# A change to a kernel

A Trainium2 kernel in Tile. Each change is traced through the code before it is run; then its result is given, and at the end why.

## The inputs

From the reference program:

~~~python
D_MODEL = 1024
BATCH = 1
SEQ = 256
DEPTH = 2
HEAD_DIM = 64
N_HEADS = 4
BRANCH_WIDTH = N_HEADS * HEAD_DIM
N_BRANCHES = 4
Q_BLOCK = 128
RMS_EPS = 1e-6
DSW_PATTERNS = ((128, 1), (512, 4), (2048, 16))
MLA_Q_RANK = 192
MLA_KV_RANK = 128
MLA_NOPE_DIM = 64
MLA_ROPE_DIM = 32
MLA_V_DIM = 64
ROPE_THETA = 10000.0
NSA_CMP_BLOCK = 32
NSA_CMP_STRIDE = 16
NSA_CMP_HIDDEN = 128
NSA_SEL_BLOCK = 64
NSA_TOP_N = 16
NSA_WINDOW = 512
NSA_KV_DIM = 64
NSA_FORCE_SCORE = 1e9
N_ALIBI_HEADS = 8
D_IN = sum(w for _, w in IN_SPLITS)
N_MIXERS = 2
N_ATTN_LAYERS = (DEPTH + 1) // 2
N_RWKV_LAYERS = DEPTH // 2
DA_HEADS = 8
DA_HEAD_DIM = D_MODEL // (2 * DA_HEADS)
DA_QBLOCK = 128
RMS_EPS_2 = 1e-5
RW_HEAD = 64
RW_HEADS = D_MODEL // RW_HEAD
RW_DECAY_LORA = max(32, int(round(1.8 * D_MODEL ** 0.5 / 32)) * 32)
RW_AAA_LORA = max(32, int(round(1.8 * D_MODEL ** 0.5 / 32)) * 32)
RW_MV_LORA = max(32, int(round(1.3 * D_MODEL ** 0.5 / 32)) * 32)
RW_GN_EPS = 64e-5
MOE_GROUPS = 4
def setup_inputs(seed=0):
    out = dict(first_inputs(seed))
    for name, value in second_inputs(seed + 1).items():
        if name != "x":
            out[name + "_2"] = value
    return out
def setup_inputs(seed=0):
    import zlib
    import numpy as np
    out = dict(_drawn_inputs(seed))
    spreads = {}
    factors = {'mla_q_norm': 7.563,
     'mla_kv_norm': 4.418,
     'nsa_b1': 8.0,
     'nsa_b2': 6.786,
     'b_merge': 8.0,
     'attn_subln_g_2': 6.259,
     'rw_w1_2': 8.0,
     'rw_w2_2': 8.0,
     'rw_a0_2': 5.66,
     'rw_k_k_2': 8.0,
     'rw_k_a_2': 7.034,
     'rw_lnx_g_2': 22.492,
     'rw_lnx_b_2': 24.318,
     'moe_rg_b_2': 8.0,
     'moe_re_b_2': 8.0}
    for name, (base, spread) in spreads.items():
        noise = np.random.default_rng([zlib.crc32(name.encode()), seed]).standard_normal(out[name].shape)
        drawn = base * np.exp(spread * noise) if base else spread * noise
        out[name] = __import__('jax').numpy.asarray(drawn.astype(out[name].dtype))
    for name, factor in factors.items():
        out[name] = (out[name] * factor).astype(out[name].dtype)
    return out
~~~

## The kernel

This version passes the check below. Parts that the changes do not touch are left out, as marked.

~~~python
import math
from contextlib import ExitStack
import numpy as np
import concourse.bass as bass
import concourse.tile as tile
from concourse import mybir
F32 = mybir.dt.float32
F32R = mybir.dt.float32r
I32 = mybir.dt.int32
AF = mybir.ActivationFunctionType
OP = mybir.AluOpType
AX = mybir.AxisListType
PSUM = bass.MemoryType.PSUM
D = 1024
# ... lines 15 to 33 left out
NAMES1 = ("aq", "ak", "cqs", "small", "cv", "av", "ga", "gb", "cq", "c4", "w1k", "w1v", "gc", *_mg(0),
          "dq", "dk", "dv", "gd", *_mg(1), *_mg(2), *_mg(3), *_four("wo"))
NAMES_A = ["q0", "k0", "v0", "v1", "q1", "k1", "q2", "k2", "v2", "v3", "q3", "k3", *_four("wo")]
NAMES_R = ("lw0", "lw1", *_four("v"), *_four("r"), "lg2", *_four("k"), *_four("wo"))
BASE_A = 2 * len(NAMES1)
BASE_R = BASE_A + len(NAMES_A)
def _block1_layer(inp, l):
# ... lines 41 to 47 left out
    unit = lambda *n: _kn(cat(*n)).reshape(128, 2048)
# ... lines 49 to 55 left out
    ch = {
        "aq": unit("a_q"), "ak": unit("a_k"), "cqs": unit("b_cq", "c_g", "b_kpe", z(D, 20)), "small": small,
        "cv": unit("c_vs", "c_vw", "b_ckv"), "av": unit("a_v"), "ga": unit("a_gate"), "gb": unit("b_gate"),
        "cq": unit("c_q"), "c4": unit("c_kc", "c_vc", "c_ks", "c_kw"), "gc": unit("c_gate"),
        "dq": unit("d_q"), "dk": unit("d_k"), "dv": unit("d_v"), "gd": unit("d_gate"),
    }
    for i in range(2):
        ch["w1" + "kv"[i]] = inp["nsa_w1"][l, i].reshape(16, 128, 128).transpose(1, 0, 2).reshape(128, 2048)
    for i in range(4):
        ch[f"br{i}"] = _kn(inp["w_branch"][l, i]).reshape(128, 2048)
        for j in range(4):
            ch[f"mg{i}{j}"] = un(inp["w_merge"][l, i], j)
        ch[f"wo{i}"] = un(inp["w_out"][l], i)
    ch = [ch[n] for n in NAMES1]
    vec = z(128, NV1)
    def put(name, a):
        vec[:a.shape[0], V1[name]:V1[name] + a.shape[1]] = a
    put("g", _col(inp["norm_g"][l]))
    put("bm", _col(inp["b_merge"][l].reshape(-1)))
    qn = inp["mla_q_norm"][l]
    put("qn", qn[:128, None])
    vec[:64, V1["qn"] + 1] = qn[128:]
    put("kvn", inp["mla_kv_norm"][l][:, None])
    put("b1", np.ascontiguousarray(inp["nsa_b1"][l].T))
    b2 = inp["nsa_b2"][l]
# ... lines 81 to 87 stand in the diff
DBG = None
def _tables():
    t = np.arange(S)
    slopes = (2.0 ** (-8.0 * (np.arange(8) + 1) / 8)).astype(np.float32)
    p = np.arange(128)[:, None]
    d = p + 128 - np.arange(256)[None, :]
    blocks, off = [], 0
    def add(name, a):
        nonlocal off
        a = np.ascontiguousarray(a, np.float32).reshape(128, -1)
        C1[name] = (off, a.shape[1])
        blocks.append(a)
        off += a.shape[1]
    add("ident", np.eye(128))
    causal = np.where(d >= 0, 0.0, NEG)
    m = (d <= 128) * 1.0 + (d % 4 == 0) + (d % 16 == 0)
    ok = (d >= 0) & (m > 0)
    lm = np.log(np.where(ok, m, 1.0))
    for h in range(4):
        add(f"a{h}", np.where(ok, slopes[0::2][h] * d - lm, NEG))
    for h in range(4):
# ... lines 109 to 131 left out
ROWS = ("fng", "ln1_g0", "ln1_b0", "ln2_g0", "ln2_b0", "ln1_g1", "ln1_b1", "ln2_g1", "ln2_b1", "lnx_g", "lnx_b")
def _rwkv_layer(inp):
# ... lines 134 to 138 left out
    lw = np.concatenate([fl(g("w1")), fl(g("a1")), np.concatenate([g("w2"), g("a2")], axis=0), fl(g("g1")),
                         z(128, 768)], axis=1)
    ch = {"lw0": lw[:, :2048], "lw1": lw[:, 2048:],
          "lg2": np.concatenate([g2[:128], np.concatenate([g2[128:], z(96, D)])], axis=1)}
# ... lines 143 to 150 left out
def _tables3():
    blocks, off = [], 0
    def add(name, a):
# ... lines 154 to 156 left out
        blocks.append(a)
        off += a.shape[1]
    s, t = np.arange(128)[:, None] % 64, np.arange(64)[None, :]
    same = np.arange(128)[:, None] // 64 == np.arange(128)[None] // 64
# ... lines 161 to 176 left out
def _attn_layer(inp):
# ... lines 178 to 180 left out
    ws = {"q": w[:, :D], "k": w[:, D:2 * D], "v": w[:, 2 * D:]}
# ... lines 182 to 189 left out
def _tables2():
    blocks, off = [], 0
    def add(name, a):
# ... lines 193 to 195 left out
        blocks.append(a)
# ... lines 197 to 199 left out
    add("slot", np.broadcast_to(c - SHIFT, (128, 128)))
# ... lines 201 to 212 left out
def layout(inp):
# ... lines 214 to 216 left out
    for l in range(2):
        ch, vec = _block1_layer(inp, l)
        wd += ch
        v1.append(vec)
# ... lines 221 to 227 left out
    rows = {"fng": inp["final_norm_g"]}
    for l in range(2):
        for n in ("ln1_g", "ln1_b", "ln2_g", "ln2_b"):
            rows[f"{n}{l}"] = inp[n + "_2"][l]
    rows["lnx_g"], rows["lnx_b"] = inp["rw_lnx_g_2"][0], inp["rw_lnx_b_2"][0]
    for i, n in enumerate(COLS):
        vec2[:, 96 + 8 * i:104 + 8 * i] = _col(rows[n])
    out["rows"] = np.stack([rows[n] for n in ROWS])
# ... lines 236 to 239 left out
    for l in range(2):
        rw.append(_kn(np.concatenate([inp["moe_rg_w_2"][l], inp["moe_re_w_2"][l]], axis=1)).reshape(128, 288))
# ... lines 242 to 247 left out
    we = np.empty((2, 32, 6, 128, 2, D), np.float32)
    we[:, :, 0:4] = gu.reshape(2, 32, 4, 2, 128, D).transpose(0, 1, 2, 4, 3, 5)
    we[:, :, 4:6] = dn.reshape(2, 32, 2, 2, 128, D).transpose(0, 1, 2, 4, 3, 5)
    out["we"] = we.reshape(2, 32, 6, 128, 2048)
    out["x"] = np.ascontiguousarray(inp["x"].reshape(2, 128, D).transpose(1, 0, 2))
# ... lines 253 to 256 left out
class K:
    def __init__(self, ctx, tc, A):
        self.tc, self.nc, self.A = tc, tc.nc, A
# ... lines 260 to 262 left out
        self.ring = pool("ring", NR_A)
        self.res = pool("res", 1)
        self.ps = self.aff = None
        self.wb = WB
        nt = A["tab"].shape[1]
# ... lines 268 to 270 left out
    def dbg(self, name, ap):
        if DBG is None:
# ... lines 273 to 275 left out
        DBG.append("dbg_" + name)
# ... lines 277 to 280 left out
    def pst(self, shape, dtype, name, tag, bufs=None):
        tag = self.pstags.get(tag, tag)
        return self.ps.tile(shape, dtype, name=name, tag=tag, bufs=self.psbufs[tag])
    def use_psum(self, pool, bufs, tags={}):
# ... lines 285 to 287 left out
    def row(self, pool, name, tag="row", c=slice(0, D)):
        n = c.stop - c.start
        t = pool.tile([128, n], F32, name="row", tag=tag, bufs={"u": 1}.get(tag[0], 2))
        i = ROWS.index(name)
        self.nc.scalar.dma_start(t, self.A["rows"][i:i + 1, c].to_broadcast([128, n]))
        return t
    def col(self, name):
        i = 96 + 8 * COLS.index(name)
        return self.vec2[:, i:i + 8]
    def ln_stats(self, pool, u, n):
        nc = self.nc
        V = nc.vector
        st = pool.tile([128, 2, D // n, 6], F32, name="lnst", tag="lnst")
# ... lines 301 to 304 left out
        def end(x, final=None, late=False):
# ... lines 306 to 308 left out
            for t in range(2):
                if late:
                    for i in range(D // n):
# ... lines 312 to 319 left out
            for t in range(2):
                m, r_ = mv[:, t, 0:1], r[:, t:t + 1]
                for h in range(2):
                    c = slice(512 * h, 512 * h + 512)
                    o = x[:, t, c]
                    if final is None:
# ... lines 326 to 341 left out
        for t in range(2):
            for h in range(2):
                self.nc.tensor.matmul(acc[t][h], self.alpha, x[:, t, 512 * h:512 * h + 512], start=start, stop=False,
                                      skip_group_check=True)
    def turn(self, x, out, tag):
        nc = self.nc
        for k2 in range(4):
            ps = self.mm_ps(tag)
            for j in range(2):
                for t in range(2):
                    f = 128 * (2 * k2 + j)
                    nc.tensor.transpose(ps[:, j, 128 * t:128 * t + 128], x[:, t, f:f + 128], self.ident)
            for j in range(2):
                self.rescale(out(2 * k2 + j), ps[:, j], 2 * k2 + j, j)
    def rescale(self, out, src, kk, vector):
        nc = self.nc
        if self.aff is None:
            (nc.vector.tensor_copy if vector else nc.scalar.copy)(out, src)
            return
        g, b = (self.col(n)[:, kk:kk + 1] for n in self.aff)
        if vector:
# ... lines 363 to 372 stand in the diff
    def load(self, i):
        w = self.ring.tile([128, 2048], F32, name="w", tag="w")
        self.nc.sync.dma_start(w, self.A["wd"][i])
        return w
    def split(self, pool, src, n, tag, bufs, shape=None):
        nc = self.nc
        hi = pool.tile([128, n], F32R, name=tag + "h", tag=tag + "h", bufs=bufs)
        lo = pool.tile([128, n], F32R, name=tag + "l", tag=tag + "l", bufs=bufs)
        v = (lambda a: a) if shape is None else (lambda a: a.rearrange("p (k n) -> p k n", k=shape))
        nc.scalar.copy(v(hi), src)
        nc.vector.tensor_sub(v(lo), src, v(hi.bitcast(F32)))
        return hi, lo
    def parts_w(self, pool, w):
        return [lambda h=h: self.split(pool, w[:, 1024 * h:1024 * h + 1024], 1024, "w", self.wb) for h in range(2)]
    def units(self, seq):
        names, order, made = [n for n, _ in seq], [], {}
        start = {}
        def reach(p):
            while len(order) <= p and len(start) < len(names):
                n, mk = seq[len(start)]
                start[n] = len(order)
# ... lines 394 to 400 left out
        def unit(name):
            i = names.index(name)
            while name not in start:
                reach(len(order))
            p = start[name]
            reach(len(order))
            n = (start[names[i + 1]] if i + 1 < len(names) else len(order)) - p
            return (part(p + q) for q in range(n))
        return unit
# ... lines 410 to 415 left out
    def fm(self, ps, w, hT):
        hh, hl = hT
        for i, (wh, wl) in enumerate(w):
# ... lines 419 to 425 left out
    def tm(self, ps, w, hT):
        hh, hl = hT
        for i, (wh, wl) in enumerate(w):
# ... lines 429 to 444 left out
    def split_T(self, pool, src, g, name, bufs=1):
# ... lines 446 to 449 left out
        for k2 in range(4):
            ps = self.pst([128, 2, 256], F32, name="tp", tag="t")
            for j in range(2):
                k = 2 * k2 + j
                for t in range(2):
                    nc.tensor.transpose(ps[:, j, 128 * t:128 * t + 128], src[:, t, 128 * k:128 * k + 128], ident)
            for j in range(2):
                k = 2 * k2 + j
                if g is None:
# ... lines 459 to 465 left out
def softmax_unit(k, pool, sp, strip, gate, norm=True):
# ... lines 467 to 470 left out
    for i, (a, b) in enumerate(((0, 256), (256, 384))):
# ... lines 472 to 477 left out
    if gate is not None:
# ... lines 479 to 481 left out
    for i, (a, b) in enumerate(((0, 256), (256, 384))):
        nc.vector.tensor_scalar(p[:, a:b], p[:, a:b], st[:, 4 + i:5 + i], None, op0=OP.mult)
    return p, None
def transpose_p(k, pool, p, bufs=2):
# ... lines 486 to 503 left out
def block1_layer(k, P, l, x):
    nc, tc = k.nc, k.tc
    if True:
# ... lines 507 to 512 left out
        xs = P.tile([128, 2, D], F32, name="xs", tag="xs")
        for t in range(2):
            k.sumsq(xs[:, t, :], x[:, t, :], ss[:, t:t + 1])
        r = k.rstd(P, ss, D, 1e-6, 2)
# ... lines 517 to 519 left out
        ld = lambda n: k.load(len(NAMES1) * l + NAMES1.index(n))
# ... lines 521 to 532 left out
        for n in NAMES1:
            if n[:2] == "br":
                seq += mgs(int(n[2]))
            elif n[:2] not in ("mg", "sm", "w1"):
                seq.append(plain(n))
        unit = k.units(seq)
        def fm_unit(c, name, scale=None):
            ps = k.mm_ps()
            k.fm(ps, unit(c), hT)
            o = P.tile([128, 2, 256], F32, name=name, tag="fm", bufs=FMB)
            if scale is None:
# ... lines 544 to 547 left out
        def tm_unit(c):
            ps = k.mm_ps()
            k.tm(ps, unit(c), hT)
# ... lines 551 to 595 left out
        def gate(i):
            ps = k.mm_ps()
            k.fm(ps, unit("g" + "abcd"[i]), hT)
# ... lines 599 to 603 left out
            yh = P.tile([128, 2, 256], F32R, name=f"yh{i}", tag="yh", bufs=3)
            yl = P.tile([128, 2, 256], F32R, name=f"yl{i}", tag="yl", bufs=3)
            nc.scalar.copy(yh, y)
            nc.vector.tensor_sub(yl, y, yh.bitcast(F32))
            yT[i] = (yh, yl)
        def merge(i):
            for u4 in range(4):
                gp = k.mm_ps()
                mw = unit(f"mg{i}{u4}")
# ... lines 613 to 658 left out
        for t in range(2):
# ... lines 660 to 665 left out
            bc = lambda a: a[:, t, None, :].to_broadcast([128, 4, a.shape[-1]])
# ... lines 667 to 701 left out
        k.fm(kcp, unit("c4"), hT)
        w1 = [ld("w1k"), ld("w1v")]
        cks = P.tile([128, 2, 256], F32, name="cks", tag="fm", bufs=FMB)
        for w in range(2):
            src = kcp[64 * w:64 * w + 64, 1, :]
            nc.scalar.copy(cks[0:64, w, :], src)
            nc.vector.tensor_copy(cks[64:128, w, :], src)
# ... lines 709 to 711 left out
        for i in range(2):
            ir = slice(64 * i, 64 * i + 64)
            src = kcp[ir, 0, :].rearrange("p (n j s) -> p j n s", n=16, s=2)
            for s_ in range(2):
                orow = slice(64 * s_, 64 * s_ + 64)
                for a in range(2):
                    nc.vector.tensor_tensor(crh[orow, i, 8 * a:8 * a + 8, :], src[:, 0:8, a:a + 15, s_],
                                            pos[ir, i, 8 * a:8 * a + 8, s_, None].to_broadcast([64, 8, 15]), op=OP.add)
# ... lines 720 to 765 left out
        nc.vector.tensor_sub(flat(scb), cst[:, 0, :, None].to_broadcast([128, 8, 32]), flat(scb))
# ... lines 767 to 773 left out
        nc.vector.tensor_mul(flat(scb), flat(scb), cst[:, 0, :, None].to_broadcast([128, 8, 32]))
# ... lines 775 to 804 left out
        for h2 in range(2):
            de = P.tile([128, 2, 384], F32, name="de", tag="de", bufs=2)
            for h in (2 * h2, 2 * h2 + 1):
# ... lines 808 to 812 left out
                zps.append(zp)
# ... lines 814 to 829 left out
                at = P.tile([128, 384], F32, name="at", tag="pt", bufs=2)
# ... lines 831 to 845 left out
        for u4 in range(4):
            ps = k.mm_ps()
            k.tm(ps, unit(f"wo{u4}"), (mh, ml))
            q = slice(256 * u4, 256 * u4 + 256)
            nc.vector.scalar_tensor_tensor(x[:, :, q], ps, 0.5, x[:, :, q], op0=OP.mult, op1=OP.add)
def final_norm(k, P, x):
    nc = k.nc
    ss = P.tile([128, 2], F32, name="fss")
    xs = P.tile([128, D], F32, name="fjunk")
    for t in range(2):
        k.sumsq(xs, x[:, t, :], ss[:, t:t + 1])
    r = k.rstd(P, ss, D, 1e-6, 2)
    nc.scalar.activation(x[:, 0, :], x[:, 0, :], AF.Copy, scale=r[:, 0:1])
    nc.vector.tensor_scalar(x[:, 1, :], x[:, 1, :], r[:, 1:2], None, op0=OP.mult)
    k.aff = "fng"
ALPHA = 4.0 ** 0.25
def attn_layer(k, P, x):
# ... lines 863 to 865 left out
    nc.scalar.dma_start(causal, k.A["tab"][:, o:o + n])
    lam = P.tile([128, 4, 64], F32, name="lam")
    nc.scalar.dma_start(lam, k.A["lam"][0:1, :].to_broadcast([128, 256]).rearrange("p (a b) -> p a b", a=4))
# ... lines 869 to 879 left out
    xT = k.split_T(P, x, k.aff and k.col("fng"), "xT")
    if k.aff:
        g = k.row(P, "fng")
        for t in range(2):
            nc.gpsimd.tensor_mul(x[:, t], x[:, t], g)
    unit = k.units([(n, lambda n=n: k.parts_w(P, k.load(BASE_A + NAMES_A.index(n)))) for n in NAMES_A])
    ojunk = P.tile([128, 128], F32, name="ojunk")
    vs, outs = {}, []
    def out(i, o, ss):
        r = k.rstd(P, ss.rearrange("p t h -> p (t h)"), 128, 1e-5, 4).rearrange("p (t h) -> p t h", t=2)
        o4 = o.rearrange("p t (h e) -> p t h e", h=2)
        for t in range(2):
            nc.vector.tensor_mul(o4[:, t], o4[:, t], r[:, t, :, None].to_broadcast([128, 2, 128]))
        hi, lo = (a[:, 2 * i:2 * i + 2] for a in oT)
# ... lines 894 to 901 left out
        w = list(unit(f"wo{i}"))
# ... lines 903 to 912 left out
    for i in range(4):
        ps = k.mm_ps()
        k.fm(ps, unit(f"q{i}"), xT)
# ... lines 916 to 918 left out
        k.fm(ps, unit(f"k{i}"), xT)
        kk = P.tile([128, 2, 256], F32, name="kk", tag="fm", bufs=6)
        nc.scalar.copy(kk, ps)
        if i % 2 == 0:
            for h in range(2):
                ps = k.mm_ps()
                k.tm(ps, unit(f"v{i + h}"), xT)
# ... lines 926 to 931 left out
        outs.append((i, o, oss))
        for j in range(2):
            h = 2 * i + j
            pm = []
            for c in range(2):
# ... lines 937 to 939 left out
                if c == 1:
                    gt = nlam.to_broadcast([128, 2])
                pm.append(softmax_unit(k, P, sp, causal, gt, norm=(c == 0)))
            (p0, _), (p1, r1) = pm
            for s_, (a, b) in enumerate(((0, 256), (256, 384))):
# ... lines 945 to 951 left out
            nc.tensor.matmul(op[:, 1, :], pt[:, 256:384], vc(1), start=False, stop=True)
            nc.vector.tensor_copy(o[:, :, 128 * j:128 * j + 128], op)
            for t in range(2):
                k.sumsq(ojunk, o[:, t, 128 * j:128 * j + 128], oss[:, t, j:j + 1])
    oT = [P.tile([128, 8, 256], F32R, name="oT", tag="xT" + n) for n in "hl"]
    for a in outs:
        out(*a)
    end(x)
    k.aff = "ln1_g0", "ln1_b0"
def plan():
    big = list(range(NSTAT, NSTAT + NBIG))
    mid = list(range(NSTAT + NBIG, 32))
    groups = [[(r, 64) for r in range(NSTAT)]]
    while big or mid:
        if big and len(groups) % 2:
            groups.append([(mid.pop(0), 64), (mid.pop(0), 64), (big.pop(0), 128)])
        else:
            groups.append([(mid.pop(0), 64) for _ in range(min(4, len(mid)) - (len(mid) == 5))])
    return groups
class Moe:
    def __init__(self, k, P, l, x):
# ... lines 973 to 979 stand in the diff
            if n < n_:
# ... lines 981 to 989 stand in the diff
            self.w[r] = [self.unit(we[self.l, e, j]) for j in range(6)]
        else:
            self.w[r] = [self.unit(we[self.l, bass.ds(e, 1), j].rearrange("o p n -> (o p) n")) for j in range(6)]
    def tab(self, name):
        o, n = C2[name]
        return self.t2[:, o:o + n]
    def route(self):
        k, P, x, nc = self.k, self.P, self.x, self.k.nc
        tb = self.tab
        self.t2 = k.t2
        rw = k.rw[:, 288 * self.l:288 * self.l + 288]
        rb = k.rw[0:36, 576 + self.l:577 + self.l]
        ones = self.ones = P.tile([128, 128], F32, name="ones")
        nc.gpsimd.memset(ones, 1.0)
        one_r, before = (P.tile([128, 128], F32R, name=n) for n in ("oner", "bef"))
        nc.gpsimd.tensor_copy(one_r, ones)
        nc.gpsimd.tensor_copy(before, tb("before"))
        xT = P.tile([128, 8, 256], F32, name="xT", tag="xg", bufs=2)
        k.turn(x, lambda kk: xT[:, kk], "mm")
        for t in range(2):
            nc.scalar.copy(self.xh[:, t], x[:, t])
            nc.gpsimd.tensor_sub(self.xl[:, t], x[:, t], self.xh[:, t].bitcast(F32))
        lp = k.pst([128, 256], F32, name="lp", tag="mm")
# ... lines 1013 to 1019 stand in the diff
            nc.tensor.transpose(lg[:, t, :], lT[0:36, 128 * t:128 * t + 128], k.ident[0:36, 0:36])
        V = nc.vector
        sm = lambda name, *sh: P.tile([128, *sh], F32, name=name)
        bc = lambda a, n: a[:, :, None].to_broadcast([128, 2, n])
        wb = lambda name, n: tb(name)[:, None, :].to_broadcast([128, 2, n])
        def first(dst, e, mx, n, wname, tmp, tmx):
            V.tensor_tensor(tmp, e, bc(mx, n), op=OP.is_equal)
            V.tensor_mul(tmp, tmp, wb(wname, n))
            V.tensor_reduce(tmx, tmp, axis=AX.X, op=OP.max)
            V.tensor_tensor(dst, tmp, bc(tmx, n), op=OP.is_equal)
        st = sm("st", 12, 2)
        e4, t4, oh4 = sm("e4", 2, 4), sm("t4", 2, 4), sm("oh4", 2, 4)
        gl = lg[:, :, 0:4]
        V.tensor_reduce(st[:, 0], gl, axis=AX.X, op=OP.max)
        V.tensor_sub(e4, gl, bc(st[:, 0], 4))
        nc.scalar.activation(e4, e4, AF.Exp)
        V.tensor_reduce(st[:, 1], e4, axis=AX.X, op=OP.add)
        V.tensor_reduce(st[:, 2], e4, axis=AX.X, op=OP.max)
        first(oh4, e4, st[:, 2], 4, "w4", t4, st[:, 3])
        V.reciprocal(st[:, 1], st[:, 1])
# ... lines 1040 to 1042 left out
        for t in range(2):
            V.tensor_mul(e32[:, t], lg[:, t, 4:36].rearrange("p (g e) -> p g e", g=4),
                         oh4[:, t, :, None].to_broadcast([128, 4, 8]))
# ... lines 1046 to 1064 left out
        M, G = P.tile([128, 2, 4, 8], F32R, name="M"), sm("G", 2, 4, 8)
        for t in range(2):
            o_ = oh4[:, t, :, None].to_broadcast([128, 4, 8])
            V.tensor_mul(M[:, t], o_, m8[:, t, None, :].to_broadcast([128, 4, 8]))
            V.tensor_mul(G[:, t], o_, oa[:, t, None, :].to_broadcast([128, 4, 8]))
# ... lines 1070 to 1086 left out
        self.Gf = G.rearrange("p t g e -> p t (g e)")
    def route2(self):
        k, P, nc = self.k, self.P, self.k.nc
# ... lines 1090 to 1103 left out
    def rank(self, row, col, tmp, pm, n):
        k, P, nc = self.k, self.P, self.k.nc
        V, tb = nc.vector, self.tab
        c = P.tile([32, 1], F32, name="rko" + n)
        V.tensor_scalar(tmp, row, col, None, op0=OP.is_gt)
# ... lines 1109 to 1118 left out
        R = P.tile([128, 4, 32], F32, name="pR" + n)
# ... lines 1120 to 1122 left out
        k, P, nc = self.k, self.P, self.k.nc
        V, tb = nc.vector, self.tab
        t = P.tile([32, 32], F32, name="ext")
        self.exc = P.tile([32, 2], F32, name="exc")
        V.tensor_mul(t, self.pm, tb("cap")[0:32])
        V.tensor_reduce(self.exc[:, 1:2], t, axis=AX.X, op=OP.add)
        V.tensor_sub(self.exc[:, 0:1], self.cnt[0:32, 32:33], self.exc[:, 1:2])
        V.tensor_scalar(self.exc[:, 0:1], self.exc[:, 0:1], 0.0, None, op0=OP.max)
        ps = k.pst([128, 32], F32, name="exs", tag="mm")
        nc.tensor.matmul(ps[:, 0:1], self.ones[0:32], self.exc[:, 0:1], start=True, stop=True)
        self.mxi = P.tile([128, 1], I32, name="mxi")
        V.tensor_copy(self.mxi, ps[:, 0:1])
    def onehot(self, C, pos, dst):
        for t in range(2):
            self.k.nc.vector.tensor_scalar(dst[:, t], self.tab("slot")[:, 0:C], pos[:, t], None, op0=OP.is_equal)
    def slots(self, C, pos, G):
        k, P, nc = self.k, self.P, self.k.nc
        o = P.tile([128, 2, 128], F32, name="o2", tag="o2")
        for t in range(2):
            s = self.tab("slot")[:, None, 0:C].to_broadcast([128, 128 // C, C])
            nc.vector.tensor_scalar(o[:, t].rearrange("p (g c) -> p g c", c=C), s, pos[:, t], None, op0=OP.is_equal)
        ps = k.pst([128, 512], F32, name="oT", tag="mm")
        for t in range(2):
# ... lines 1146 to 1152 stand in the diff
        return oT, gs
    def gather(self, xg, oh, w):
        k, P, nc = self.k, self.P, self.k.nc
        for k2 in range(4):
            ps = k.mm_ps()
            for j in range(2):
                f = slice(128 * (2 * k2 + j), 128 * (2 * k2 + j) + 128)
                for t in range(2):
                    mv = oh[:, t, 0:w]
                    nc.tensor.matmul(ps[:, j, 0:w], self.xh[:, t, f], mv, start=(t == 0), stop=False)
                    nc.tensor.matmul(ps[:, j, 0:w], self.xl[:, t, f], mv, start=False, stop=(t == 1))
            for j in range(2):
                k.rescale(xg[:, 2 * k2 + j, 0:w], ps[:, j, 0:w], 2 * k2 + j, j)
            yield
    def xg_tile(self):
        return self.P.tile([128, 8, 256], F32, name="xg", tag="xg", bufs=2)
    def expert(self, C, xg, w, fill, before=lambda: None):
        k, P, nc = self.k, self.P, self.k.nc
        V = nc.vector
        n = 128 // C
        W = 512 // n
        ps = [k.pst([128, 512], F32, name="gu", tag="mm") for _ in range(2 if n == 1 else 1)]
        for kk in range(8):
            wk = w[kk // 2][:, 1024 * (kk % 2):1024 * (kk % 2) + 1024].rearrange("p (u n) -> p u n", u=2)
            st, sp = kk == 0, kk == 7
            if kk % 2 == 0:
                before()
            if n == 1:
                for u in range(2):
                    nc.tensor.matmul(ps[u], xg[:, kk, :], wk[:, u, :], start=st, stop=sp)
            else:
                for g in range(n):
# ... lines 1185 to 1191 stand in the diff
        fill(0)
# ... lines 1193 to 1199 stand in the diff
        for kk in range(4):
            st, sp = kk == 0, kk == 3
            wk = w[4 + kk // 2][:, 1024 * (kk % 2):1024 * (kk % 2) + 1024]
            if n == 1:
                for u in range(2):
                    nc.tensor.matmul(yp[u], aT[:, 128 * kk:128 * kk + 128], wk[:, 512 * u:512 * u + 512], start=st, stop=sp)
            else:
                g0, b0 = divmod(kk, 4 // n)
                s_ = aT[:, 128 * b0 + C * g0:128 * b0 + C * g0 + C]
                for g in range(n):
                    nc.tensor.matmul(yp[0][C * g:C * g + C, 0:2 * W], s_, wk[:, 2 * W * g:2 * W * g + 2 * W],
                                     start=st, stop=sp)
        return yp
    def scaled(self, y, gs):
# ... lines 1214 to 1221 stand in the diff
        return out
    def combine(self, oT, ys, first, last):
        nc = self.k.nc
        for u in range(2):
            (yh, yl), r = (ys[u], slice(0, 128)) if len(ys) == 2 else (ys[0], slice(64 * u, 64 * u + 64))
            for t in range(2):
                o = self.acc[t][u]
                tt = oT[r, 128 * t:128 * t + 128]
                nc.tensor.matmul(o, tt, yh[r], start=first, stop=False, skip_group_check=True)
                nc.tensor.matmul(o, tt, yl[r], start=False, stop=last, skip_group_check=True)
    def overflow(self):
        k, P, nc = self.k, self.P, self.k.nc
        V, tb = nc.vector, self.tab
        key, row = (P.tile([32, n], F32, name="ov" + str(n)) for n in (1, 64))
        V.scalar_tensor_tensor(key, self.exc[:, 0:1], 32.0, tb("natc")[0:32], op0=OP.mult, op1=OP.add)
        ps = k.pst([128, 32], F32, name="ovr", tag="mm")
        nc.tensor.matmul(ps[0:32], key.to_broadcast([32, 32]), k.ident[0:32, 0:32], start=True, stop=True)
        V.tensor_copy(row[:, 0:32], ps[0:32])
        pm = P.tile([32, 32], F32, name="ovp")
        R, oi = self.rank(row[:, 0:32], key, row[:, 32:64], pm, "o")
        cp = k.pst([128, 32], F32, name="ovc", tag="mm")
        nc.tensor.matmul(cp, self.exc[:, 1:2].to_broadcast([32, 128]), pm, start=True, stop=True)
        pos = P.tile([128, 2, 32], F32, name="ovs")
        V.tensor_sub(pos, R[:, 0:2], cp[:, None, :].to_broadcast([128, 2, 32]))
        for r in range(7):
# ... lines 1247 to 1249 left out
            for part in range(2 if r < 2 else 1):
# ... lines 1251 to 1254 left out
                oT, gs = self.slots(128, pos[:, :, r:r + 1], R[:, 2:4, r:r + 1])
# ... lines 1256 to 1259 left out
                self.combine(oT, self.scaled(y, gs), False, True)
    def run(self, out=None):
        k, P, x, nc, l = self.k, self.P, self.x, self.k.nc, self.l
        for r in range(NSTAT):
            self.load(r, r)
        self.xh = P.tile([128, 2, D], F32R, name="xh")
        self.xl = P.tile([128, 2, D], F32R, name="xl")
        self.route()
        self.acc = [[k.pst([128, 512], F32, name=f"acc{t}{u}", tag=f"acc{t}{u}") for u in range(2)] for t in range(2)]
        groups = plan()
        got = {}
        def prep(i):
            oh = P.tile([128, 2, 256], F32R, name="oh", tag="oh", bufs=2)
            xg = self.xg_tile()
            w = 0
            for r, C in groups[i]:
                pos = self.posm if r < NSTAT else self.posR
                self.onehot(C, pos[:, :, r:r + 1], oh[:, :, w:w + C])
                got[r] = xg[:, :, w:w + C]
                w += C
            yield from self.gather(xg, oh, w)
# ... lines 1281 to 1287 stand in the diff
            if n < len(seq) and seq[n][1] in got:
                r = seq[n][1]
                pos = self.posm if r < NSTAT else self.posR
                metas[n] = self.slots(seq[n][2], pos[:, :, r:r + 1], (self.Gf if r < NSTAT else self.GR)[:, :, r:r + 1])
        meta(0)
        nxt = iter(())
        with k.tc.manual_schedule(engines={mybir.EngineType.PE}):
            for n, (i, r, C) in enumerate(seq):
                if r >= NSTAT:
# ... lines 1297 to 1302 stand in the diff
                def fill(j):
                    if j == 0:
                        while pend:
                            pend.pop(0)()
                        for _ in range(1 if len(groups[i]) == 4 else 2):
                            next(nxt, None)
                        if n == 4:
                            self.excess()
                    else:
                        if last:
                            for _ in nxt:
                                pass
                            if i + 2 == len(groups):
                                pend.append(lambda: k.skip(self.acc, x, False))
                        meta(n + 1)
                y = self.expert(C, got[r], self.w[r], fill, lambda: next(pre, None))
                oT, gs = metas[n]
# ... lines 1320 to 1331 stand in the diff
def weave(tile, ks, finish, out, kTs, oT, make):
    now, live, done = 0.0, [], set()
    n = dict(t=0, k=0, f=0, o=0)
    def start(rank, kind, f):
        live.append([rank, kind, n[kind], f(n[kind]), now, 0])
        n[kind] += 1
    while n["o"] < 4 or live:
        kinds = [g[1] for g in live]
        if n["k"] < 4 and "k" not in kinds and 2 * n["k"] - KAHEAD < n["t"]:
            start(100 + n["k"], "k", ks)
        if n["t"] < 8 and n["t"] // 2 in kTs and kinds.count("t") < NLIVE and \
                all(g[5] >= NFRONT for g in live if g[1] == "t"):
            start(10 * n["t"], "t", tile)
        if len(kTs) == 4 and not oT:
            oT.extend(make(i) for i in "hl")
        if oT and n["f"] < 4 and "f" not in kinds and {("t", 2 * n["f"]), ("t", 2 * n["f"] + 1)} <= done:
            start(20 * n["f"] + 15, "f", finish)
        if n["o"] < 4 and "o" not in kinds and n["t"] == 8 and ("f", n["o"]) in done and \
                all(g[2] == 7 and g[5] >= NFRONT for g in live if g[1] == "t"):
            start(90 + n["o"], "o", out)
        ready = [g for g in live if g[4] <= now]
# ... lines 1353 to 1355 left out
            pe, wait = next(g[3])
            now += pe + 0.1
            g[4], g[5] = now + wait, g[5] + 1
        except StopIteration:
            live.remove(g)
            done.add((g[1], g[2]))
def rwkv_layer(k, P, x, then):
    nc = k.nc
    chain = ExitStack()
    Q = chain.enter_context(k.tc.tile_pool(name="chain", bufs=1))
    V, T, ACT, G = nc.vector, nc.tensor, nc.scalar, nc.gpsimd
    t3 = P.tile([128, k.A["tab3"].shape[1]], F32, name="t3")
    ACT.dma_start(t3, k.A["tab3"])
    def tb(name):
        o, n = C3[name]
        return t3[:, o:o + n]
    vec = k.vec2
    v2 = lambda name, j, i=0: vec[:, V2[name] + 8 * i + j:V2[name] + 8 * i + j + 1]
    hw0 = P.tile([128, 16], F32, name="hw0")
    V.tensor_scalar(hw0, vec[:, V2["w0"]:V2["w0"] + 16], 0.5, None, op0=OP.mult)
    ld = lambda n: k.load(BASE_R + NAMES_R.index(n))
# ... lines 1377 to 1383 stand in the diff
        V.tensor_scalar(xx[:, q, 0:1], xT[h][:, :, 0:1], -1.0, None, op0=OP.mult)
        (G if h == 2 else V).tensor_sub(xx[:, q, 1:256], xT[h][:, :, 0:255], xT[h][:, :, 1:256])
    def mix(i, out_tag):
        m = P.tile([128, 8, 256], F32, name="mix", tag=out_tag)
        for kk in range(8):
            V.scalar_tensor_tensor(m[:, kk, :], xx[:, kk, :], v2("mu", kk, i), xT[kk // 2][:, kk % 2, :], op0=OP.mult, op1=OP.add)
        return m
    def mix_split(i, swap=False):
        hi = P.tile([128, 8, 256], F32R, name="mh", tag="hTh")
        lo = P.tile([128, 8, 256], F32R, name="ml", tag="hTl")
        for kk in range(8):
            m = P.tile([128, 256], F32, name="mx", tag="mx", bufs=2)
            V.scalar_tensor_tensor(m, xx[:, kk, :], v2("mu", kk, i), xT[kk // 2][:, kk % 2, :], op0=OP.mult, op1=OP.add)
            if swap:
                d = lambda a: a[:, kk, :].rearrange("p (t e n) -> p t e n", t=2, e=2)
                s4 = m.rearrange("p (t e n) -> p t e n", t=2, e=2)
                for e in range(2):
                    ACT.copy(d(hi)[:, :, 1 - e, :], s4[:, :, e, :])
                    V.tensor_sub(d(lo)[:, :, 1 - e, :], s4[:, :, e, :], d(hi)[:, :, 1 - e, :].bitcast(F32))
            else:
                ACT.copy(hi[:, kk, :], m)
# ... lines 1405 to 1413 left out
    G.memset(hid, 0.0)
# ... lines 1415 to 1430 left out
    UV = [P.tile([128, D], F32, name=f"uv{c}") for c in range(4)]
    xv = mix_split(2, swap=True)
    for u4 in range(4):
        ps = k.mm_ps("f")
        k.tm(ps, unit(f"v{u4}"), xv)
# ... lines 1436 to 1441 left out
    for u4 in range(4):
        ps = k.mm_ps("f")
        k.fm(ps, unit(f"r{u4}"), xr)
# ... lines 1445 to 1448 left out
    ysw = P.tile([128, 2, D], F32, name="ysw", tag="xx")
# ... lines 1450 to 1453 left out
    def tile(j):
# ... lines 1455 to 1477 left out
        G.tensor_tensor(nv, nv, k.nhalf[:, 0:4], op=OP.pow)
# ... lines 1479 to 1511 left out
        G.tensor_mul(b4(ar)[:, :, 1:3, :], q4(Rr), d4[:, :, :, 1:65])
        V.scalar_tensor_tensor(av, kn, -1.0, av, op0=OP.mult, op1=OP.mult)
        V.tensor_mul(b4(bk)[:, :, 0::3, :], q4(av), q4(di))
        G.tensor_mul(b4(bk)[:, :, 1:3, :], q4(kp), q4(di))
        at = Tt("lw_", [128, 256])
# ... lines 1517 to 1531 left out
        G.memset(bz, 0.0)
# ... lines 1533 to 1538 left out
        for h in range(2):
# ... lines 1540 to 1547 left out
            bc = lambda m, n: tb(m)[:, None, None, :].to_broadcast([128, 2, n, 64])
            V.tensor_mul(AD[:, u2].rearrange("p t (e n) -> p t e n", e=2), g4[:, :, 0::3],
                         tb("strict").rearrange("p (e n) -> p e n", e=2)[:, None].to_broadcast([128, 2, 2, 64]))
# ... lines 1551 to 1561 left out
        dup = lambda m: tb(m)[:, None, None, :].to_broadcast([128, 4, 2, 64])
        w2 = lambda a: a.rearrange("p u (e n) -> p u e n", e=2)
        G.tensor_mul(w2(pn[:, 0]), w2(AD), dup("jt1"))
        V.tensor_mul(pn[:, 1], Lm, tb("j1")[:, None, :].to_broadcast([128, 4, 128]))
        yield 0.0, 2.0
        for i in range(2):
            V.tensor_add(pn[:, i], pn[:, i], k.ident[:, None, :].to_broadcast([128, 4, 128]))
        yield 0.0, 0.6
        for m in (2, 4, 8, 16, 32):
# ... lines 1571 to 1574 left out
            V.tensor_mul(w2(zz), w2(pz), dup(f"j{m}"))
            yield 0.9, 0.7
            pds = []
            for i in ((1, 0) if m < 32 else (0,)):
                pd = k.pst([128, 4, 128], F32, name="pd", tag=zt)
                pds.append((i, pd))
# ... lines 1581 to 1601 left out
        for c in range(4):
# ... lines 1603 to 1618 left out
            if c < 3:
                T.matmul(sp, BK[:, c, :], UV[c][:, f], start=False, stop=True, skip_group_check=True)
                Sn = Q.tile([128, 128], F32, name="S", tag="S", bufs=4)
                G.memset(Sn, 0.0)
                for h in range(2):
                    hs = slice(64 * h, 64 * h + 64)
                    dl = dx[hs, c, 64:65]
                    if S is None:
                        V.tensor_scalar(Sn[hs, hs], sp[hs, hs], dl, None, op0=OP.mult)
                    else:
                        sd = Q.tile([128, 64], F32, name="sd", tag="sd", bufs=2)
                        G.tensor_scalar(sd[hs], S[hs, hs], dl, None, op0=OP.mult)
# ... lines 1631 to 1633 left out
    def finish(u4):
# ... lines 1635 to 1639 left out
        lg, lb = k.row(P, "lnx_g", c=c), k.row(P, "lnx_b", c=c)
# ... lines 1641 to 1643 left out
        for t in range(2):
            V.tensor_sub(y[:, t], y[:, t], s3(0)[:, t, :, None].to_broadcast([128, 4, 64]))
# ... lines 1646 to 1650 left out
        G.tensor_tensor(st[:, 2], st[:, 1], k.nhalf[:, 0:8], op=OP.pow)
        yield 0.0, 3.0
        for t in range(2):
            for e in range(2):
                eo = slice(64 * (1 - e), 64 * (1 - e) + 64)
                G.tensor_mul(tmp[eo, t], UV[2 * t + e][eo, c].rearrange("p (h n) -> p h n", h=4),
                             srk[eo, t, 4 * u4:4 * u4 + 4, None].to_broadcast([64, 4, 64]))
            tf = tmp[:, t].rearrange("p h n -> p (h n)")
            G.tensor_add(tf, tf, lb)
        yield 0.0, 2.0
        for t in range(2):
            yf, tf = ysw[:, t, c], tmp[:, t].rearrange("p h n -> p (h n)")
            V.tensor_mul(y[:, t], y[:, t], s3(2)[:, t, :, None].to_broadcast([128, 4, 64]))
# ... lines 1664 to 1666 left out
        for jj in range(2):
# ... lines 1668 to 1672 left out
            T.matmul(gp, g2[0:32, D + 128 * j:D + 128 * j + 128], gh[0:32, 1], start=False, stop=True)
# ... lines 1674 to 1680 left out
            ACT.copy(oT[0][:, j, :], m)
            V.tensor_sub(oT[1][:, j, :], m, oT[0][:, j, :].bitcast(F32))
    kTs = {}
    def ks(u4):
        w = unit(f"k{u4}")
        ps = k.mm_ps("mm")
        hh, hl = xk
        for i, (wh, wl) in enumerate(w):
# ... lines 1689 to 1700 left out
    def out(u4):
# ... lines 1702 to 1704 left out
        w = list(unit(f"wo{u4}"))
        for i, t, h in [(i, t, h) for i in range(2) for t in range(2) for h in range(2)] if u4 < 3 else \
                [(i, t, h) for t in range(2) for h in range(2) for i in range(2)]:
            kk, c, f = 2 * u4 + i, slice(128 * t, 128 * t + 128), slice(512 * h, 512 * h + 512)
            k.mm3(acc[t][h], (oT[0][:, kk, c], oT[1][:, kk, c]), (w[i][0][:, f], w[i][1][:, f]), False, kk == 7)
            yield 0.65, 0.0
    oT = []
    weave(tile, ks, finish, out, kTs, oT, lambda i: P.tile([128, 8, 256], F32R, name="oT" + i, tag="hT" + i))
# ... lines 1713 to 1716 left out
    k.aff = "ln1_g1", "ln1_b1"
# ... lines 1718 to 1720 left out
def program(tc, A, out, start="l0", stop="out"):
    with ExitStack() as ctx:
        k = K(ctx, tc, A)
        nc = k.nc
        x = k.res.tile([128, 2, D], F32, name="x", tag="x")
        nc.sync.dma_start(x, A["x"])
        order = ["l0", "l1", "fin", "attn", "moe0", "rwkv", "moe1"]
        run = order[order.index(start):]
        if stop in order:
            run = run[:run.index(stop) + 1]
        idn = k.cst.tile([128, 128], F32, name="idn")
        nc.scalar.dma_start(idn, A["tab"][:, 0:128])
# ... lines 1733 to 1735 left out
        if "moe0" in run or "moe1" in run:
            k.t2 = k.cst.tile([128, A["tab2"].shape[1]], F32, name="t2")
            nc.scalar.dma_start(k.t2, A["tab2"])
            k.rw = k.cst.tile([128, 578], F32, name="rw")
            nc.scalar.dma_start(k.rw, A["rw"])
        k.vec2 = k.cst.tile([128, A["vec2"].shape[1]], F32, name="vec2")
        nc.scalar.dma_start(k.vec2, A["vec2"])
        with tc.tile_pool(name="psA", bufs=1, space=PSUM) as ps:
            k.use_psum(ps, PS_A)
            if "l0" in run or "l1" in run:
                with tc.tile_pool(name="b1c", bufs=1) as c1, tc.tile_pool(name="b1", bufs=1) as P:
                    k.tabt = c1.tile([128, A["tab"].shape[1]], F32, name="tab")
                    nc.sync.dma_start(k.tabt, A["tab"])
                    k.vec1 = c1.tile([128, 2 * NV1], F32, name="vec1")
                    nc.sync.dma_start(k.vec1, A["vec1"])
# ... lines 1751 to 1753 left out
            if "fin" in run:
                with tc.tile_pool(name="fin", bufs=1) as P:
                    final_norm(k, P, x)
            ring2 = ctx.enter_context(ExitStack())
            def open_ring2():
                k.ring2 = ring2.enter_context(tc.tile_pool(name="ring2", bufs=1, side="right", reuse_waits="tile"))
            if "attn" in run:
                open_ring2()
                with tc.tile_pool(name="attn", bufs=1) as P:
                    attn_layer(k, P, x)
            elif "moe0" in run:
                open_ring2()
        for l in range(2):
            if l == 1 and "rwkv" in run:
                with tc.tile_pool(name="psR", bufs=1, space=PSUM) as ps, tc.tile_pool(name="rwkv", bufs=1) as P:
                    k.use_psum(ps, PS_R, {"t": "mm"})
                    k.wb = WB_R
                    rwkv_layer(k, P, x, open_ring2 if "moe1" in run else lambda: None)
            elif l == 1 and "moe1" in run:
                open_ring2()
            if f"moe{l}" in run:
                with tc.tile_pool(name=f"psM{l}", bufs=1, space=PSUM) as ps, tc.tile_pool(name=f"moe{l}", bufs=1) as P:
                    k.use_psum(ps, PS_M, {"t": "mm"})
                    Moe(k, P, l, x).run(out if l == 1 and stop == "out" else None)
# ... lines 1778 to 1784 stand in the diff
    from concourse.bass_utils import run_bass_kernel_spmd
    arrays = layout(inputs)
    nc = bacc.Bacc("TRN2", target_bir_lowering=False, num_devices=1)
    aps = {n: nc.dram_tensor("in_" + n, a.shape, mybir.dt.from_np(a.dtype), kind="ExternalInput").ap()
           for n, a in arrays.items()}
    out = nc.dram_tensor("out", (S, D), F32, kind="ExternalOutput").ap()
    with tile.TileContext(nc) as tc:
        program(tc, aps, out.rearrange("(t p) d -> p t d", t=2))
    r = run_bass_kernel_spmd(nc, [{"in_" + n: a for n, a in arrays.items()}], core_ids=[0])
    return r.results[0]["out"].reshape(1, S, D)
~~~

## The check

Each version is built for the chip and then run in the instruction-level simulator with its race detector on. The run must end, and the outputs must be finite and agree with the reference within bounds. A version can fail by a data race, a semaphore race, a deadlock, NaN or inf, wrong values, a read of memory that it has not written, or a refusal by the build. The simulator fills memory that was never written with NaN and refuses most reads of bytes that still belong to an earlier tile. Tile gives a tile its slot at its first write; tiles of one tag take their slots in the order in which the code first writes them, while other ready work may be reordered; a deadlock over slots is found when the kernel is built. The race detector takes semaphore waits and drains, with what follows from them, as order. Queue order serves between TensorE's matmuls and transposes, except in the row-tile case below; on another engine it does not order a compute instruction's write after an earlier compute instruction's read, whatever the distance. It also counts as data races, when nothing orders them, two engines on one PSUM bank and 32-partition quadrant, reads included; two matmuls from different row tiles of one tiling mode into one bank and quadrant; and two Pool instructions in which different Q7 cores both read or both write the same 16 partitions, the cores being counted from each operand's start partition. A wait on an engine's compute instruction covers its earlier compute instructions. Most reads of SBUF or PSUM bytes last written under another tensor's name are refused, padding included.

## Change 1, to the kernel above

~~~diff
--- before.py
+++ after.py
@@ -81,7 +81,7 @@
     put("b2", np.concatenate([b2, b2], axis=1).T)
     put("pos", np.tile(inp["nsa_pos"][l].transpose(2, 0, 1).reshape(64, 64), (2, 1)))
     return ch, vec
-NR_A, NR_B, NR_C = 6, (7, 7), (2, 2)
+NR_A, NR_B, NR_C = 6, (7, 7), (4, 4)
 WB, WB_R = 3, 2
 C1 = {}
 FMB = 7
@@ -363,10 +363,10 @@
             nc.vector.tensor_scalar(out, src, g, b, op0=OP.mult, op1=OP.add)
         else:
             nc.scalar.activation(out, src, AF.Identity, scale=g, bias=b)
-    def affine(self, pool, x, tags, engine):
+    def affine(self, x, rows, engine):
         if self.aff is None:
             return
-        g, b = (self.row(pool, n, tag=t) for n, t in zip(self.aff, tags))
+        g, b = rows(self.aff)
         for t in range(2):
             engine.tensor_mul(x[:, t], x[:, t], g)
             engine.tensor_add(x[:, t], x[:, t], b)
@@ -973,7 +973,7 @@
         self.k, self.P, self.l, self.x = k, P, l, x
         self.nload = 0
         self.w = {}
-    def unit(self, src):
+    def slot(self):
         k, n = self.k, self.nload % (NR_A + NR_B[self.l] + NR_C[self.l])
         self.nload += 1
         for pool, tag, n_ in ((k.ring2, "w2", NR_B[self.l]), (k.ring, "w", NR_A), (self.P, "w3", NR_C[self.l])):
@@ -981,9 +981,18 @@
                 break
             n -= n_
         n = n_
-        w = pool.tile([128, 2048], F32, name="w", tag=tag, bufs=n)
-        k.nc.sync.dma_start(w, src)
+        return pool.tile([128, 2048], F32, name="w", tag=tag, bufs=n)
+    def unit(self, src):
+        w = self.slot()
+        self.k.nc.sync.dma_start(w, src)
         return w
+    def rows(self, names):
+        w, out = self.slot(), []
+        for i, n in enumerate(names):
+            j = ROWS.index(n)
+            out.append(w[:, D * i:D * i + D])
+            self.k.nc.sync.dma_start(out[-1], self.k.A["rows"][j:j + 1].to_broadcast([128, D]))
+        return out
     def load(self, r, e):
         we = self.k.A["we"]
         if isinstance(e, int):
@@ -1013,7 +1022,7 @@
         rw3 = rw.rearrange("p (k n) -> p k n", k=8)
         for kk in range(8):
             nc.tensor.matmul(lp[0:36], rw3[:, kk, :], xT[:, kk, :], start=(kk == 0), stop=(kk == 7))
-        lT = P.tile([128, 256], F32, name="lT")
+        lT = P.tile([128, 512], F32, name="lT", tag="a")[:, 0:256]
         nc.vector.tensor_scalar(lT[0:36], lp[0:36], rb, None, op0=OP.add)
         lg = k.pst([128, 2, 36], F32, name="lg", tag="mm")
         for t in range(2):
@@ -1146,7 +1155,7 @@
             nc.tensor.transpose(ps[:, 128 * t:128 * t + 128], o[:, t], k.ident)
         for t in range(2):
             nc.tensor.matmul(ps[:, 256:257], o[:, t], G[:, t], start=(t == 0), stop=(t == 1), skip_group_check=True)
-        oT = P.tile([128, 256], F32R, name="ohT", tag="ohT", bufs=3)
+        oT = P.tile([128, 256], F32R, name="ohT", tag="ohT", bufs=2)
         nc.scalar.copy(oT, ps[:, 0:256])
         gs = P.tile([128, 1], F32, name="gs", tag="gs", bufs=3)
         nc.vector.tensor_copy(gs, ps[:, 256:257])
@@ -1185,7 +1194,7 @@
                     nc.tensor.matmul(ps[0][C * g:C * g + C, 0:2 * W].rearrange("p (u n) -> p u n", u=2), xg[:, kk, :],
                                      wk[:, :, W * g:W * g + W], start=st, stop=sp)
         hg, hu = (ps[0], ps[1]) if n == 1 else (ps[0][:, 0:W], ps[0][:, W:2 * W])
-        a = P.tile([128, 512], F32, name="a", tag="a", bufs=2)[:, 0:W]
+        a = P.tile([128, 512], F32, name="a", tag="a", bufs=1)[:, 0:W]
         nc.scalar.activation(a, hg, AF.Tanh, scale=0.5)
         V.scalar_tensor_tensor(a, a, 1.0, hg, op0=OP.add, op1=OP.mult)
         V.scalar_tensor_tensor(a, a, 0.5, hu, op0=OP.mult, op1=OP.mult)
@@ -1193,7 +1202,7 @@
         tp = k.pst([128, 512], F32, name="aTp", tag="mm")
         for b in range(4 // n):
             nc.tensor.transpose(tp[:, 128 * b:128 * b + 128], a[:, 128 * b:128 * b + 128], k.ident)
-        aT = P.tile([128, 512], F32, name="aT", tag="aT", bufs=2)
+        aT = P.tile([128, 512], F32, name="aT", tag="aT", bufs=1)
         nc.scalar.copy(aT[:, 0:W], tp[:, 0:W])
         fill(1)
         yp = [k.pst([128, 512], F32, name="yp", tag="mm") for _ in range(2 if n == 1 else 1)]
@@ -1214,8 +1223,8 @@
         k, P, nc = self.k, self.P, self.k.nc
         out = []
         for p in y:
-            yh = P.tile([128, 512], F32R, name="yh", tag="yh", bufs=2)
-            yl = P.tile([128, 512], F32R, name="yl", tag="yl", bufs=2)
+            yh = P.tile([128, 512], F32R, name="yh", tag="yh", bufs=1)
+            yl = P.tile([128, 512], F32R, name="yl", tag="yl", bufs=1)
             nc.scalar.activation(yh, p, AF.Copy, scale=gs)
             nc.vector.scalar_tensor_tensor(yl, p, gs, yh.bitcast(F32), op0=OP.mult, op1=OP.subtract)
             out.append((yh, yl))
@@ -1281,7 +1290,6 @@
         pre = prep(0)
         next(pre)
         self.route2()
-        k.affine(P, x, ("yr", "yr"), nc.gpsimd)
         seq = [(i, r, C) for i, g in enumerate(groups) for r, C in g]
         metas, pend = {}, []
         def meta(n):
@@ -1297,6 +1305,8 @@
                     e = nc.values_load(self.ordi[0:1, r:r + 1], engines=[mybir.EngineType.SP], min_val=0, max_val=31,
                                        skip_runtime_bounds_check_because="an order of 32 experts holds 0 to 31")
                     self.load(r, e)
+                if n == 20:
+                    k.affine(x, self.rows, nc.gpsimd)
                 first, last = r == groups[i][0][0], r == groups[i][-1][0]
                 if first and i + 1 < len(groups):
                     nxt = prep(i + 1)
@@ -1320,12 +1330,12 @@
                 ys = self.scaled(y, gs)
                 pend.append(lambda oT=oT, ys=ys, n=n: self.combine(oT, ys, n == 0, n == len(seq) - 1))
             pend.pop()()
+        if out is not None:
+            g, b = self.rows((f"ln2_g{l}", f"ln2_b{l}"))
         mxv = nc.values_load(self.mxi[0:1, 0:1], min_val=0, max_val=512,
                              skip_runtime_bounds_check_because="there are 512 assignments")
         with k.tc.If(mxv > 0):
             self.overflow()
-        if out is not None:
-            g, b = (k.row(P, f"ln2_{n}{l}", tag="yr") for n in "gb")
         stats, end = k.ln_stats(P, self.acc, 512)
         end(x, out and (g, b, out), True)
         k.aff = f"ln2_g{l}", f"ln2_b{l}"
@@ -1377,7 +1387,7 @@
     unit = k.units([(n, lambda n=n: k.parts_w(P, ld(n))) for n in NAMES_R if n[0] != "l"])
     xT = [Q.tile([128, 2, 256], F32, name=f"xT{h}", tag="Gr" if h < NCH else "BK", bufs=NCH) for h in range(4)]
     k.turn(x, lambda kk: xT[kk // 2][:, kk % 2], "f")
-    k.affine(P, x, ("uv0", "uv1"), G)
+    k.affine(x, lambda names: [k.row(P, n, tag="uv" + i) for n, i in zip(names, "01")], G)
     xx = P.tile([128, 8, 256], F32, name="xx", tag="xx")
     for h in range(4):
         q = slice(2 * h, 2 * h + 2)
@@ -1778,7 +1788,7 @@
                 ring2.close()
         if stop != "out":
             with tc.tile_pool(name="end", bufs=1) as P:
-                k.affine(P, x, ("row", "row"), nc.vector)
+                k.affine(x, lambda names: [k.row(P, n) for n in names], nc.vector)
             nc.sync.dma_start(out, x)
 def kernel(**inputs):
     import concourse.bacc as bacc
~~~

### Trace

1. Hunks in order.
   - `NR_C` goes from (2, 2) to (4, 4), so tag `w3` in the moe pool has four [128, 2048] slots.
   - `affine` takes a `rows` callable.
   - `unit` splits into `slot` plus a DMA, and a new `rows` puts two broadcast rows in one weight slot.
   - `lT` moves to tag `a`.
   - `ohT` goes 3→2; `a`, `aT`, `yh` and `yl` go 2→1.
   - The early `affine` is removed and reappears at `n == 20`.
   - The ln2 rows load before the `If`, from a weight slot.
   - Two other `affine` callers pass lambdas.

2. Space. Added: 2 × 8 KiB = 16 KiB per partition. Removed: `yr` 2 × 4 = 8, `lT` 1, `ohT` 1, `a` 2, `aT` 2, `yh` 2, `yl` 2, which is 18 KiB. The pool shrinks by 2 KiB, assuming `yr` has no hidden user, so growth is no concern.

3. Slot choice. The cycle is 7 + 6 + 4 = 17: indices 0–6 are `w2`, 7–12 are `w`, 13–16 are `w3`. After the `break`, `n = n_` gives `bufs` the pool's own count, as before. `k.load` uses tag `w` of the same ring with the same shape, so the tags agree.

4. `rows` shapes. `w[:, D * i:D * i + D]` for i = 0, 1 covers 0:1024 and 1024:2048, the whole tile. The source `A["rows"][j:j + 1]` is [1, 1024] broadcast to 128 partitions; it is F32 to F32, so the SP queue is legal for it. `ROWS` holds `ln1_g0`, `ln1_b0`, `ln1_g1`, `ln1_b1`, `ln2_g1` and `ln2_b1`. Both halves are written before any read.

5. `lT`. Tag `a` is first used without `bufs` in a pool of `bufs=1`, later with `bufs=1`, so the counts agree. `lT[0:36]` is written by Vector over 256 columns and the transposes read `lT[0:36, ...]` only. Then `a` is written over 0:W. With n = 2, W = 256, and the transposes read 2 × 128 = 256 columns; with n = 1 they read 512 of 512. No stale byte under the name `lT` is read. The first `a` needs the `lT` transposes finished, and those lie in `route`, before any expert.

6. `ohT` with two slots. `meta(0)` takes one. At n = 0, `fill(1)` calls `meta(1)`: two live. At n = 1, `fill(0)` pops `pend` and runs combine(0), then `fill(1)` calls `meta(2)`, which takes the slot of oT(0). At n = 31, `meta(32)` fails `n < len(seq)`. Peak is two.

7. `yh` and `yl` with one slot, where `y` has two parts (C = 128). `scaled` writes yh0, yl0, then yh1, yl1, yet combine is deferred to the next `fill(0)`. Does yh1 wait for something behind it? yh1 needs yh0 released, which is after the u = 0 matmuls of `combine`: `for u ...: for t ...` reads yh0/yl0 in four matmuls before any yh1. These need oT, yh0 and yl0 only. TensorE order is fixed: gate-up of n+1, then combine u = 0, then u = 1. Does gate-up or gather need yh1? The gather's PSUM is emptied by ScalarE or VectorE `rescale`, which can go ahead as ready work, since yh1 has no slot yet. No cycle over the tile itself.

8. That delay also holds PSUM: yp[1] stays until yh1 and yl1 are written. `acc` takes four banks, leaving at most four for `mm` (`PS_M` is unseen). In `plan`, each 128 stands last in its group after two 64s, and a following group starts with a 64, whose expert takes one `gu`. Live before `fill(0)`: yp[1] and one `gu`. Two gather tiles in flight would still fit in four; with fewer slots the gather would wait on its own `rescale`, not on yh1. In overflow the combine follows `scaled` at once, so u = 0 frees yh0 directly.

9. `a` and `aT`. a(n+1) waits for the transposes of a(n), and aT(n+1) for the down matmuls of n, both earlier in TensorE order. This costs overlap only. The `yh` of n+1 waits for combine(n), which ran in `fill(0)` of n+1.

10. The moved `affine`. Who reads x between the old and new places? `gather` reads `self.xh` and `self.xl`, copied in `route` before either place. The next printed reader is `k.skip(self.acc, x, False)`, queued when `i + 2 == len(groups)` at the last expert of the penultimate group. The last group has at most four members, so n ≥ 27 there, and 20 precedes it. `k.aff` is not replaced until after `end`, so `rescale` still uses the same columns.

11. Its slot. Before it 21 × 6 = 126 units were taken; 126 mod 17 = 7, tag `w`. The DMA waits for an older expert's unit, freed by TensorE. GpSimd then multiplies and adds, legal on SBUF, and frees the slot. Expert 21's units queue behind on SP, and they need nothing that GpSimd delays permanently. Tile orders the writes of x against `route`'s reads and the later `skip`.

12. The ln2 rows for l = 1. 192 + 1 = 193 units precede; 193 mod 17 = 6, the last of `w2`. The tile is held through the `If`, because `end(x, out and (g, b, out), True)` reads it afterwards. Does overflow need that very slot? Its load lines are left out; six units per round would start at index 7: round 0 fills the six `w`, round 1 takes four `w3` and two `w2`, round 2 takes five `w2` and one `w`. `w2` then has six slots to share. The slots come from a free pool rather than a fixed rotation, so a held one is simply not offered. Even a round whose units serve two parts (r < 2) needs at most two of `w2`; round 2's fifth waits for round 1's, which is released inside the block. Were the rotation fixed, the held slot would block at overflow's seventh `w2` tile; the allocator as described does not do that.

13. Does the rows DMA issue before the block? It is coded ahead, and tiles of one tag are first written in code order, so overflow's units cannot overtake it. `values_load` of `mxi` is independent.

14. Other callers. The rwkv lambda gives tags `uv0` and `uv1`, as before; the `end` pool path is skipped with `stop == "out"`.

15. Weighing. No certain fault was found. The riskiest new access is the read of g and b after `overflow()` from a slot of the weight ring; it is closed by the free-pool allocation and by index 193 falling in `w2`, where seven slots leave six. The second is single `yh`, closed by combine's `for u in range(2)` order. The forecast is a pass, with a slot deadlock around the `If` as the chief remaining risk.

Verdict before the run: it passes the check (chance of passing: 72 in 100).

### Result

The version deadlocked.

~~~text
DeadlockException: Deadlock detected!
Tile w_18721 (needed by I-18437, BassTileConditionalBlock from kernel.py::1337) is waiting for a slot of tag 'w2' of pool 'ring2' (bufs=7); only 1 of that tag's slots is held (by w_18427), but this control-flow block can't start until as many are free as its body uses.
If the tiles on a line above must be live at the same time, raise bufs= for their tag or give some of them another tag.
  line 1801, in kernel: with tile.TileContext(nc) as tc:
~~~

## Trying a fix

The block of `with k.tc.If(mxv > 0):` cannot start: its tile w_18721 waits for tag `w2` of `ring2` (bufs=7) while w_18427 holds one slot. Tile demands beforehand as many free slots as the body uses, so the body needs all seven. The holder is the ln2 tile: 192 expert units and the one `affine` tile precede it, and 193 mod 17 = 6 is the last `w2` index. The change put `self.rows((f"ln2_g{l}", f"ln2_b{l}"))` ahead of the block, yet `end` reads it after. Step 12's six slots shared inside the block do not satisfy this rule. The tile must not live across the block; `w` or `w3` likely fill up there too, so the load belongs behind it. The `n == 20` rows end earlier and need no mending.

~~~diff
--- before.py
+++ after.py
@@ -1331,10 +1331,10 @@
                 pend.append(lambda oT=oT, ys=ys, n=n: self.combine(oT, ys, n == 0, n == len(seq) - 1))
             pend.pop()()
-        if out is not None:
-            g, b = self.rows((f"ln2_g{l}", f"ln2_b{l}"))
         mxv = nc.values_load(self.mxi[0:1, 0:1], min_val=0, max_val=512,
                              skip_runtime_bounds_check_because="there are 512 assignments")
         with k.tc.If(mxv > 0):
             self.overflow()
+        if out is not None:
+            g, b = self.rows((f"ln2_g{l}", f"ln2_b{l}"))
         stats, end = k.ln_stats(P, self.acc, 512)
         end(x, out and (g, b, out), True)
~~~

With the load behind the block, no weight tile has to outlive it: every earlier expert and `affine` use can finish, so all seven `w2` slots come free. The rows then take a slot that the block has released, and both halves are written before `end` reads them. No tile or byte is added. The remaining risk is a fault that the deadlock hid, in the single `yh`, `a` or `aT` slots or the moved `affine`; a pass is likely. Chance of passing: 86 in 100.

The patched version passed the check.

The run confirms that nothing else stops the check once the ln2 load stands behind the block; the patched version was not run on a chip. The patch cures the fault: the held slot is gone, and the rows still use a weight slot. It gives up starting their DMA ahead of the block. "a slot that the block has released" is a guess, because the load lines of `overflow` are left out.

## Why change 1 failed

Tile schedules everything inside an `If` as one discrete unit, and by the message that unit starts only when the slots its body uses are free together. The held slot would come free only after `end`, and `end` reads the `acc` tiles that `overflow` adds to inside the block, so neither can move. The passing kernel loaded these rows after the block, under tag `yr`, so they held no weight slot across it.

On a chip. The build stops while the instructions are being ordered, so no program exists and nothing reaches a chip.

The trace in hindsight. Step 12 went wrong, and step 15 rests on it. It found the right tile, index and tag, then closed with "`w2` then has six slots to share" and "a held one is simply not offered". That treats the block's body as ordinary instructions that take slots one by one. It was assumed, not checked, that a block may start with fewer free slots than its body uses.

The step's own count, itself a guess at left-out load lines, pointed the other way: two `w2` tiles in round 1 and five in round 2 already make seven, the whole tag. Setting that beside the one tile held across the block shows seven needed and six free.

Step 13's order of the rows DMA is right but worsens the case: it fixes the held slot before the block. The patched version showed no second fault.

To carry over. When a change keeps a tile live across a control-flow block, count the slots of its tag that the block's body uses as one demand, and check that they fit beside the held one.
